# A change to a kernel

A Trainium2 kernel in Tile for eight cores. Each change is traced through the code before it is run; then its result is given, and at the end why.

## The inputs

From the reference program:

~~~python
D_MODEL = 1024
BATCH = 1
SEQ = 1024
DEPTH = 1
FOX_HEADS = 8
FOX_HEAD_DIM = 64
FOX_WIDTH = FOX_HEADS * FOX_HEAD_DIM
Q_BLOCK = 128
RWKV_HEADS = 8
RWKV_HEAD_DIM = 64
RWKV_WIDTH = RWKV_HEADS * RWKV_HEAD_DIM
DECAY_LORA = 64
AAA_LORA = 64
GATE_LORA = 128
LN_X_EPS = 64e-5
N_BRANCHES = 2
SHIFT_WIDTH = 3 * RWKV_WIDTH + DECAY_LORA + AAA_LORA + GATE_LORA
IN_SPLITS = [FOX_WIDTH, 2 * FOX_WIDTH, 3 * FOX_WIDTH, 3 * FOX_WIDTH + FOX_HEADS,
             3 * FOX_WIDTH + FOX_HEADS + SHIFT_WIDTH]
D_IN = 3 * FOX_WIDTH + FOX_HEADS + SHIFT_WIDTH + N_BRANCHES * D_MODEL
RWKV_SPLITS = [RWKV_WIDTH, 2 * RWKV_WIDTH, 3 * RWKV_WIDTH, 3 * RWKV_WIDTH + DECAY_LORA,
               3 * RWKV_WIDTH + DECAY_LORA + AAA_LORA]
N_GROUPS = 4
EXPERTS_PER_GROUP = 8
N_EXPERTS = N_GROUPS * EXPERTS_PER_GROUP
TOP_K = 2
D_EXPERT = 512
MOE_BLOCK = 128
NORM_EPS = 1e-6
kernel_name = 'fox_rwkv7_hmoe_adaln_block'
~~~

The reference program's inputs, by name, type and shape, before any split over the cores:

~~~text
x: bfloat16 [1, 1024, 1024]
c: bfloat16 [1, 1024]
ada_w: bfloat16 [1, 1024, 6144]
ada_b: bfloat16 [1, 6144]
norm1_g: bfloat16 [1, 1024]
w_in: bfloat16 [1, 1024, 5384]
fox_forget_b: bfloat16 [1, 8]
shift_mu: bfloat16 [1, 1792]
rwkv_w0: bfloat16 [1, 512]
rwkv_w2: bfloat16 [1, 64, 512]
rwkv_a0: bfloat16 [1, 512]
rwkv_a2: bfloat16 [1, 64, 512]
rwkv_g2: bfloat16 [1, 128, 512]
rwkv_k_k: bfloat16 [1, 512]
rwkv_k_a: bfloat16 [1, 512]
rwkv_r_k: bfloat16 [1, 8, 64]
ln_x_g: bfloat16 [1, 512]
ln_x_b: bfloat16 [1, 512]
w_out_fox: bfloat16 [1, 512, 1024]
w_out_rwkv: bfloat16 [1, 512, 1024]
w_o: bfloat16 [1, 1024, 1024]
norm2_g: bfloat16 [1, 1024]
router_group_w: bfloat16 [1, 1024, 4]
router_group_b: bfloat16 [1, 4]
router_expert_w: bfloat16 [1, 1024, 32]
router_expert_b: bfloat16 [1, 32]
exp_w1: bfloat16 [1, 32, 1024, 512]
exp_w3: bfloat16 [1, 32, 1024, 512]
exp_w2: bfloat16 [1, 32, 512, 1024]
final_g: bfloat16 [1024]
~~~

## The kernel

This version passes the check below. Parts that the changes do not touch are left out, as marked.

~~~python
import ml_dtypes
import numpy as np
from concourse import mybir, bass
F32 = mybir.dt.float32
BF = mybir.dt.bfloat16
F16 = mybir.dt.float16
I32 = mybir.dt.int32
U32 = mybir.dt.uint32
A = mybir.ActivationFunctionType
O = mybir.AluOpType
AX = mybir.AxisListType
RG = [list(range(8))]
# ... lines 13 to 35 left out
        self.pool, self.lo, self.hi, self.cur, self.top = pool, lo, hi, lo, lo
    def t(self, shape, dt, name):
        n = _SZ[dt]
        for s in shape[1:]:
            n *= s
        n = (n + 31) // 32 * 32
        off = self.cur
        self.cur += n
        self.top = max(self.top, self.cur)
        assert self.cur <= self.hi, (name, self.cur, self.hi)
        return self.pool.tile(list(shape), dt, name=name, offset=off)
    def reset(self, to=None):
# ... lines 48 to 61 left out
def kernel(tc, ins, outs):
    nc = tc.nc
    pid = nc.partition_id()
    V, S, G, T = nc.vector, nc.scalar, nc.gpsimd, nc.tensor
# ... lines 66 to 85 left out
    K = 1024
    with tc.sbuf_pool(name="sb", bufs=1) as pool, tc.psum_pool(name="psp", bufs=8) as pp:
        P = Arena(pool, 0, 54 * K + 512)
        EX = Arena(pool, 111 * K, 207 * K)
        Gr = Arena(pool, 54 * K + 512, 86 * K + 512)
        R1 = Arena(pool, 86 * K + 512, 135 * K)
        R2 = Arena(pool, 135 * K, 207 * K + 512)
        LGa = Arena(pool, 135 * K, 143 * K)
        FX = Arena(pool, 143 * K, 155 * K)
        FX2 = FX
        R2.cur = 155 * K
        def ps(shape, dt=F32, name="ps", tag="ps"):
            return pp.tile(list(shape), dt, name=name, tag=tag, bufs={"ps": 4, "fx": 3, "gt": 1}[tag])
# ... lines 99 to 101 left out
        ident = P.t([128, 128], F32, "ident")
# ... lines 103 to 142 left out
        def small_loads():
# ... lines 144 to 162 left out
            nc.sync.dma_start(out=rbias[:, 0:4], in_=ins["router_group_b"][0:1, :].to_broadcast([128, 4]))
            nc.sync.dma_start(out=rbias[:, 4:36], in_=ins["router_expert_b"][0:1, :].to_broadcast([128, 32]))
            nc.sync.dma_start(out=tid[:], in_=ttab[:, :])
        identb = P.t([128, 128], BF, "identb")
        identh = P.t([128, 128], F16, "identh")
        mhalf = P.t([128, 8], F32, "mhalf")
        V.memset(mhalf[:], -0.5)
        ones = P.t([128, 128], F32, "ones")
        V.memset(ones[:], 1.0)
# ... lines 172 to 179 left out
        Whi = R1.t([128, 8, 320], BF, "Whi")
        Wlo = R1.t([128, 8, 320], BF, "Wlo")
        WW = [Whi, Wlo]
        vw_off = R1.cur
        VW = R1.t([128, 8, 2, 65], BF, "VW")
        rsh = R1.t([128, 512], F32, "rsh")
        junk = FX.t([128, 1024], BF, "junk")
        FX.reset()
        def bcast(dst, col, terms, n):
            for c in range(n):
                for q in range(terms):
                    T.matmul(dst(c), col(c, q), identb[:], start=q == 0, stop=q == terms - 1)
        def split(dst, src, tmp):
            n = dst.shape[2]
            V.tensor_copy(dst[:, :, 0], src)
# ... lines 195 to 223 stand in the diff
                for h in range(2):
                    T.matmul(pst[h][:, c:c + 1], src[64 * h:64 * h + 64, c * 128:(c + 1) * 128], ones[64 * h:64 * h + 64, 0:1], start=True, stop=True)
            for h in range(2):
                V.tensor_copy(dst[:, 4 * h:4 * h + 4], pst[h][:])
        mod = P.t([128, 48], F32, "mod")
        sh1, sc1, gt1, sh2, sc2, gt2 = [mod[:, j * 8:(j + 1) * 8] for j in range(6)]
        cs = P.t([128, 8, 2], BF, "cs")
        def modpart(w, lo, n, nm, gated=()):
# ... lines 232 to 237 left out
            V.tensor_tensor(mine[:], mine[:], adab[:, lo:lo + n], O.add)
            for g in gated:
                V.tensor_copy(g, mine[:, 0:1])
            mod8 = P.t([128, 8, n], F32, "mod8" + nm)
            with tc.collective(replica_groups=RG, shared_outs=[mod8[:]], sems=1, stream="mod" + nm) as cc:
                (recv,) = cc.sems
                inc = cc.remote_dma_broadcast_einops(mod8[:], mine[:], remote_sem=recv, repeat="R p f -> S p R f")
# ... lines 245 to 250 stand in the diff
                if FL:
                    FL.pop(0)()
        with tc.manual_schedule(engines={ET.PE, ET.DVE, ET.Activation, ET.Pool}):
            csf = P.t([128, 8], F32, "csf")
            S.activation(csf[:], cT[:], A.Tanh, scale=0.5)
# ... lines 256 to 258 left out
            V.tensor_tensor(cs[:, :, 1], csf[:], cs[:, :, 0], O.subtract)
            V.tensor_copy(identb[:], ident[:])
            V.tensor_copy(identh[:], ident[:])
            mod8a = modpart(adaA, 0, 2, "A", [xst[i][:, 0:1] for i in range(1, 8)])
# ... lines 263 to 268 left out
            names = ["mur", "muk", "muv", "w0", "a0", "kk", "ka", "rk", "mwa", "mg"]
            pc = {n: prc[:, i:i + 1] for i, n in enumerate(names)}
            prx = P.t([128, 14], F32, "prx")
            V.tensor_scalar(prx[:, 0:10], prc[:, 0:10], -1.0, 1.0, O.mult, O.add)
            for i, n in enumerate(names):
                pc["1" + n] = prx[:, i:i + 1]
            V.tensor_scalar(prx[:, 10:13], prc[:, 3:7:1][:, 0:3], 0.5, None, O.mult)
            pc["hw0"], pc["ha0"] = prx[:, 10:11], prx[:, 11:12]
            V.tensor_scalar(prx[:, 12:13], prc[:, 6:7], 0.5, None, O.mult)
            V.tensor_scalar(prx[:, 13:14], prc[:, 6:7], -0.5, 1.0, O.mult, O.add)
            pc["hka"], pc["1hka"] = prx[:, 12:13], prx[:, 13:14]
# ... lines 280 to 293 left out
            for k in range(8):
                if k in (0, 3, 6):
                    S.activation(Whi[:, k, 0:128], Wraw[:, k, 0:128], A.Identity, scale=gs1[:, k:k + 1])
                else:
                    G.tensor_scalar(Whi[:, k, 0:128], Wraw[:, k, 0:128], gs1[:, k:k + 1], None, O.mult)
                V.scalar_tensor_tensor(Wlo[:, k, 0:128], Wraw[:, k, 0:128], gs1[:, k:k + 1], Whi[:, k, 0:128], O.mult, O.subtract)
                if k % 2 == 1:
                    xload(4 + k // 2)
            def scale_w(hi, lo, c0, c1, eng):
                n = c1 - c0
                f = qk[:, 0:8 * n].rearrange("p (k c) -> p k c", k=8)
                G.tensor_tensor(f, Wraw[:, :, c0:c1], gs1[:].unsqueeze(2).to_broadcast([128, 8, n]), O.mult)
                if eng is S:
                    S.copy(hi, f)
                else:
                    G.tensor_copy(hi, f)
                G.tensor_tensor(lo, f, hi, O.subtract)
            o_k = proj_hj(1)
            rstd = P.t([128, 8], F32, "rstd")
            V.tensor_scalar(rstd[:], ss[:], 1.0 / 1024, 1e-6, O.mult, O.add)
            G.tensor_tensor(rstd[:], rstd[:], mhalf[:, 0:8], O.pow)
            scale_w(Whi[:, :, 128:192], Wlo[:, :, 128:192], 128, 192, G)
            pb = ps([128, 4, 2], name="pb", tag="gt")
            bias = P.t([128, 4], F32, "bias")
# ... lines 318 to 323 left out
            rsq = P.t([128, 8, 3], BF, "rsq")
            tm8 = P.t([128, 8], F32, "tm8")
            split(rsq, rstd[:], tm8[:])
            V.tensor_reduce(bias[:], pb[:], AX.X, O.add)
# ... lines 328 to 333 stand in the diff
                bcast(lambda c: pr[:, c, :], lambda c, q: rsq[:, 4 * h + c, q:q + 1].to_broadcast([128, 128]), 3, 4)
                S.copy(rsb[:, h * 512:(h + 1) * 512], pr[:].rearrange("p c t -> p (c t)"))
                prs.append(pr)
            for h in range(2):
                S.copy(rsh[64 * h:64 * h + 64, :], prs[h][64 * h:64 * h + 64].rearrange("p c t -> p (c t)"))
            o_r = proj_hj(0)
            yo = FX2.t([128, 8, 129], F32, "yo")
            hts_off = P.cur
            hTs = P.t([128, 2, 8, 129], BF, "hTs")
            for k in range(8):
                V.scalar_tensor_tensor(yo[:, k, :], xTp[:, bass.ds(pid * 128 + (63 + 1024 * k), 129)], gs1[:, k:k + 1], rsp[:, bass.ds(pid * 128 + 15, 129)], O.mult, O.mult)
            for k in range(8):
                S.activation(hTs[:, 0, k, :], yo[:, k, :], A.Identity, bias=sh1[:, k:k + 1])
                V.scalar_tensor_tensor(hTs[:, 1, k, :], yo[:, k, :], sh1[:, k:k + 1], hTs[:, 0, k, :], O.add, O.subtract)
            plw = ps([128, 2, 129], name="plw")
            for j in range(2):
# ... lines 350 to 391 stand in the diff
            vf = P.t([128, 8, 65], F32, "vf")
            VH = P.t([128, 8, 2, 64], BF, "VH")
            def vproj_mm(lo, n):
                pv = ps([128, 3, 2, 65], name="pv", tag="fx")
                for i in range(n):
                    for k in range(8):
                        T.matmul(pv[:, i], xT[:, k, (lo + i) * 128:(lo + i + 1) * 128], VW[:, k], start=k == 0, stop=k == 7)
                return pv
            def vproj_ev(lo, n, pv):
                vs = vf[:, lo:lo + n, :]
                S.copy(vs, pv[:, 0:n, 0, :])
                V.tensor_tensor(vs, vs, pv[:, 0:n, 1, :], O.add)
# ... lines 404 to 419 stand in the diff
                    for h in range(2):
                        T.matmul(o[64 * h:64 * h + 64, :], lhs, LG[0][pr, 4 * h:4 * h + 4, q, :], start=q == 0, stop=q == 1)
# ... lines 422 to 435 stand in the diff
            Pp = R2.t([128, 512], F32, "Pp")
            kk_end = R2.cur
            bt = R2.t([128, 512], F32, "bt")
            kt = R2.t([128, 512], F32, "kt")
            AR = R2.t([128, 4, 2, 128], F32, "AR")
            Pend = P.t([128, 8], F32, "Pend")
            zf = P.t([128, 3, 8], F32, "zf")
            z, ab, lf = zf[:, 0, :], zf[:, 1, :], zf[:, 2, :]
            v4 = lambda t: t[:].rearrange("p (c t) -> p c t", c=4)
# ... lines 445 to 456 stand in the diff
                S.activation(Pp[:, hs], cl[:, hs], A.Exp, scale=-EH)
            def elementwise(c2):
                hs = slice(c2 * 256, c2 * 256 + 256)
                c4 = slice(2 * c2, 2 * c2 + 2)
                V.scalar_tensor_tensor(bt[:, hs], bt[:, hs], 0.5, iP[:, hs], O.mult, O.mult)
                V.scalar_tensor_tensor(AR[:, c4, 0, 1:128], v4(kk)[:, c4, 1:128], -1.0, v4(Pp)[:, c4, 0:127], O.mult, O.mult)
                V.tensor_scalar(AR[:, c4, 0, 0], v4(kk)[:, c4, 0], -1.0, None, O.mult)
                V.tensor_tensor(AR[:, c4, 1, :], v4(rr)[:, c4], v4(Pp)[:, c4], O.mult)
                V.tensor_tensor(kt[:, hs], kx[:, hs], iP[:, hs], O.mult)
            elementwise(0)
            elementwise(1)
            pe_ = v4(Pp)
            G.tensor_copy(Pend[0:64, 0:3], pe_[0:64, 0:3, 127])
            S.copy(Pend[64:128, 3:4], pe_[0:64, 3, 127:128])
            G.tensor_copy(Pend[64:128, 4:7], pe_[64:128, 0:3, 127])
            G.tensor_copy(mincl[:], C["mincl"])
            G.tensor_scalar(tmpB[:], rr[:], pc["rk"], None, O.mult)
            G.tensor_tensor(tmpB[:], tmpB[:], kx[:], O.mult)
            def qk_units():
                st = {}
                for h in range(2):
                    for k0 in range(0, 8, 2):
                        def u(h=h, k0=k0):
                            if k0 == 0:
                                st[h] = ps([128, 512], name="pqkj", tag="gt")
                            for k in (k0, k0 + 1):
                                for q in range(2):
                                    T.matmul(st[h][:], WW[q][:, k, 192:320], xT[:, k, h * 512:(h + 1) * 512], start=k == 0 and q == 0, stop=k == 7 and q == 1)
                            if k0 == 6:
# ... lines 486 to 495 stand in the diff
                w = Gr.t([128, 8, 512], BF, "wgt%d" % g4)
                if g4 < 2:
                    V.tensor_copy(w[:, 0, 0:1], LG[0][:, 0, 0, 0:1])
                nc.sync.dma_start(out=w[:], in_=wk[:, :, 3336 + 512 * g4:3848 + 512 * g4])
                wgt.append(w)
# ... lines 501 to 503 left out
            G.tensor_copy(zt[:, 0:1], LG[1][:, 0, 0, 0:1])
            G.memset(zt[:], 0.0)
            for h in range(2):
                nc.sync.dma_start(out=Yd[h][:, :].rearrange("(a p) c -> p a c", p=128), in_=zt[:].unsqueeze(1).to_broadcast([128, 9, 512]))
            R1.reset()
            TMa = R1.t([128, 8, 3, 64], F32, "TM")
            TM = [TMa[:, c] for c in range(8)]
            LTh = [R1.t([128, 4, 128], F16, "LTh%d" % h) for h in range(2)]
            LTl = [R1.t([128, 4, 128], F16, "LTl%d" % h) for h in range(2)]
            assert R1.cur <= xt_off
            R1.reset(vw_off)
            RHS = [R1.t([128, 4, 128], F32, "RHS%d" % h) for h in range(2)]
            RHb = [R1.t([128, 4, 128], BF, "RHb%d" % h) for h in range(2)]
# ... lines 517 to 523 stand in the diff
            ncb = FX.t([128, 1024], F32, "ncb")
            ncd = FX.t([128, 8, 128], F32, "ncd")
            qa_off = P.cur
# ... lines 527 to 531 left out
            def u_cum():
                pcu = ps([128, 2, 8], name="pcu", tag="fx")
                T.matmul(pcu[:, 0, :], mincl[:], lf, start=True, stop=True)
                T.matmul(pcu[:, 1, :], ones[:], lf, start=True, stop=True)
                V.memset(tot[:], 0.0)
                V.tensor_copy(tot[:, 1:8], pcu[:, 1, 0:7])
                V.tensor_tensor_scan(pre[:], ones[:, 0:8], tot[:], 0.0, O.mult, O.add)
                V.tensor_tensor(cum[:], pcu[:, 0, :], pre[:], O.add)
                V.tensor_scalar(cum[:], cum[:], -8.0, None, O.mult)
                split(cuq, cum[:], tm8[:])
            def u_ncb(h):
                pr = ps([128, 4, 128], name="prc", tag="fx")
                bcast(lambda c: pr[:, c, :], lambda c, q: cuq[:, 4 * h + c, q:q + 1].to_broadcast([128, 128]), 3, 4)
                S.copy(ncb[:, h * 512:(h + 1) * 512], pr[:].rearrange("p c t -> p (c t)"))
                G.tensor_tensor(ncd[:, 4 * h:4 * h + 4, :], ncb[:, h * 512:(h + 1) * 512].rearrange("p (c t) -> p c t", c=4), C["causal"].unsqueeze(1).to_broadcast([128, 4, 128]), O.add)
            def u_qka():
                G.tensor_scalar(qk[:], qk[:], bias[:, 3:4], None, O.add)
                G.tensor_copy(QA[0:64, :], qk[0:64, :])
                G.tensor_copy(KA[64:128, :], qk[64:128, :])
                G.tensor_tensor(QA[64:128, :], qk[0:64, :], QA[0:64, :], O.subtract)
# ... lines 552 to 557 stand in the diff
                for b, src in ((0, bt), (1, kt)):
                    for h in range(2):
                        T.matmul(p1[h][:, b], src[H2[h], sl], AR[H2[h], c], start=True, stop=True)
                ptm = [ps([128, 4, 64], name="ptm", tag="fx") for h in range(2)]
                for j, src in enumerate((bt[:, sl], kt[:, sl], vv[:, sl], AR[:, c, 0, :])):
                    for h in range(2):
                        T.transpose(ptm[h][:, j, :], src[H2[h]], ident[H2[h], H2[h]])
                for h in range(2):
                    cc_ = 4 * h + c
                    V.tensor_tensor(CMt[cc_][:].rearrange("p (b a) t -> p b a t", b=2), p1[h][:], mpair.unsqueeze(1).to_broadcast([128, 2, 2, 128]), O.mult)
                    S.copy(TM[cc_][:], ptm[h][:, 0:3, :])
                    S.copy(RHS[h][:, c, 0:64], ptm[h][:, 3, :])
                for h in range(2):
# ... lines 571 to 587 stand in the diff
                for g4 in range(4):
                    step = 2 if g4 < 2 else 1
                    for m0 in range(0, 4, step):
                        def u(g4=g4, m0=m0, step=step):
# ... lines 592 to 594 left out
                            for m in range(m0, m0 + step):
                                for k in range(8):
                                    wl = wgt[g4][:, k, m * 128:(m + 1) * 128]
                                    if g4 < 2:
                                        T.matmul(pgt[:, m, :], wl, hT16[:, k, :], start=k == 0, stop=k == 7)
# ... lines 600 to 602 left out
                            if m0 + step == 4:
                                gsl = gates[:, g4 * 4:g4 * 4 + 4, :]
                                S.activation(gsl, pgt[:], A.Tanh, scale=0.5)
                                G.tensor_scalar(gsl, gsl, 0.5, 0.5, O.mult, O.add)
# ... lines 607 to 611 left out
            def u_mod():
# ... lines 613 to 615 left out
                V.tensor_tensor(s2p[:, :, 1], sh2, s2p[:, :, 0], O.subtract)
# ... lines 617 to 619 left out
                prb = ps([128, 36], name="prb", tag="fx")
# ... lines 621 to 629 left out
                for n, j in (("gt1", 2), ("gs2", 4), ("sh2", 3), ("gt2", 5)):
                    rowt[n] = P.t([128, 1024], F32, "row" + n)
                    src = modd[8 * j:8 * j + 8, :].rearrange("a b -> (a b)").unsqueeze(0).to_broadcast([128, 1024])
                    nc.sync.dma_start(out=rowt[n][:], in_=src)
            R2c = R2.cur
            R2.cur = kk_off + 4 * K
            Nm = R2.t([128, 4, 64], F32, "Nm")
            G0 = R2.t([128, 8, 64], F32, "G0")
            QT = R2.t([128, 4, 128], F32, "QT")
            St = R2.t([128, 8, 64], F32, "St")
            Yt = R2.t([128, 8, 64], F32, "Yt")
            Ys = R2.t([128, 8, 64], F32, "Ys")
            gg = R2.t([128, 8, 64], F32, "gg")
            assert R2.cur <= kk_end
            R2.cur = R2c
            OT = R2.t([128, 8, 128], F32, "OT")
            gB = R2.t([128, 8, 64], F32, "gB")
            bst = P.t([128, 8], F32, "bst")
            bcv = lambda ap, n: ap.unsqueeze(1).to_broadcast([128, n, 64])
            def u_gg():
                pg = ps([128, 8, 64], name="pgg", tag="fx")
                for i in range(8):
                    for q in range(2):
                        T.matmul(pg[:, i, :], LG[1][:, i, q, :], g2s[:], start=q == 0, stop=q == 1)
                S.copy(gg[:], pg[:])
                tok_sum(bst, tmpB)
            def u_gb():
                G.tensor_tensor(gB[:], TMa[:, :, 2, :], bst[:].unsqueeze(2).to_broadcast([128, 8, 64]), O.mult)
                G.tensor_tensor(gB[:], gB[:], bcv(lbr[:], 8), O.add)
                G.tensor_tensor(gB[:], gB[:], gg[:], O.mult)
                G.tensor_tensor(gg[:], gg[:], bcv(lgr[:], 8), O.mult)
# ... lines 661 to 670 stand in the diff
            Zb = [R1.t([128, 4, 128], F16, "Zb%d" % h) for h in range(2)]
            bc4 = lambda ap: ap.unsqueeze(1).to_broadcast([128, 4, 128])
            idh = identh[:]
# ... lines 674 to 678 left out
            for lv in range(7):
                pzz = []
                for h in range(2):
                    pz_ = ps([128, 4, 128], name="pzt", tag="fx")
                    for c in range(4):
# ... lines 684 to 689 stand in the diff
                        for c in range(4):
                            T.matmul(pT[h][:, c, :], idh if lv == 0 else Xb[h][:, c, :], Zb[h][:, c, :], start=False, stop=True, skip_group_check=True)
                        S.copy(Tb[h][:], pT[h][:])
                    for c in range(4):
                        T.matmul(pX[h][:, c, :], Zb[h][:, c, :], idh if lv == 0 else Xb[h][:, c, :], start=False, stop=True, skip_group_check=True)
                    if h == 0:
                        V.tensor_copy(Xb[h][:], pX[h][:])
                    else:
                        S.copy(Xb[h][:], pX[h][:])
            WU = [R1.t([128, 4, 128], F32, "WU%d" % h) for h in range(2)]
            W0 = [R1.t([128, 4, 128], BF, "W0%d" % h) for h in range(2)]
            assert R1.cur <= xt_off + 16 * K
            for h in range(2):
                pw = ps([128, 4, 128], name="pw")
                for c in range(4):
                    T.matmul(pw[:, c, :], Xb[h][:, c, :], RHb[h][:, c, :], start=True, stop=True)
                S.copy(W0[h][:], pw[:])
                V.tensor_tensor(RHS[h][:], RHS[h][:], W0[h][:], O.subtract)
            fill(1)
            for h in range(2):
# ... lines 710 to 713 left out
                V.tensor_tensor(RHb[h][:], pl[:], RHS[h][:], O.add)
                fill(1)
            for h in range(2):
                pr2 = ps([128, 4, 128], name="pr2")
                for c in range(4):
                    T.matmul(pr2[:, c, :], Xb[h][:, c, :], RHb[h][:, c, :], start=True, stop=True)
                V.tensor_tensor(WU[h][:], pr2[:], W0[h][:], O.add)
                fill(1)
# ... lines 722 to 724 left out
            Pb = [pool.tile([128, 1024], BF, name="Pb%d" % i, offset=pb_off + 2 * K * i) for i in range(2)]
            PT = [R2.t([128, 8, 128], BF, "PT%d" % i) for i in range(2)]
            mx = P.t([128, 8, 4], F32, "mx")
            rs = P.t([128, 8, 2], F32, "rs")
            def foxA(i):
# ... lines 730 to 753 stand in the diff
                for k in range(i + 1):
                    T.transpose(tp[:, k, :], pbx[:, k * 128:(k + 1) * 128], identb[:])
                V.reciprocal(rs[:, i, 1:2], rs[:, i, 0:1])
                S.copy(ptx[:, 0:i + 1, :], tp[:, 0:i + 1, :])
            def foxC(i):
                ptx = PT[i % 2]
                po = ps([128, 2, 64], name="po", tag="fx")
                for k in range(i + 1):
                    T.matmul(po[:], ptx[:, k, :], VH[:, k], start=k == 0, stop=k == i)
# ... lines 763 to 769 stand in the diff
                    fox.append(lambda i=blocks[n_ - 1]: foxB(i))
                if n_ >= 2:
                    fox.append(lambda i=blocks[n_ - 2]: foxC(i))
            fox.append(lambda: foxB(0))
# ... lines 774 to 808 stand in the diff
                V.tensor_tensor(y_, py, yst[:, 0, sl].unsqueeze(2).to_broadcast([128, n, 64]), O.subtract)
                S.activation(q_, y_, A.Square)
                V.tensor_reduce(yst[:, 1, sl], q_, AX.X, O.add)
                V.tensor_scalar(yst[:, 1, sl], yst[:, 1, sl], 1.0 / 64, 64e-5, O.mult, O.add)
                G.tensor_tensor(yst[:, 2, sl], yst[:, 1, sl], mhalf[:, sl], O.pow)
            def gn2(lo, hi):
# ... lines 815 to 835 stand in the diff
            wof = Gr.t([128, 8, 1024], BF, "wof")
            nc.sync.dma_start(out=wof[0:64], in_=ins["w_out_fox"][0].rearrange("(h i) d -> i h d", i=64))
            nc.sync.dma_start(out=wof[64:128], in_=ins["w_out_rwkv"][0].rearrange("(h i) d -> i h d", i=64))
# ... lines 839 to 843 left out
            SND = pool.tile([128, 8, 2, 128], BF, name="SND", offset=qa_off)
            for h in range(2):
                pot = ps([128, 4, 128], name="pot")
                for c in range(4):
                    T.transpose(pot[:, c, :], OT[:, 4 * h + c, :], ident[:])
                S.copy(SND[:, 4 * h:4 * h + 4, 0, :], pot[:])
                V.tensor_tensor(SND[:, 4 * h:4 * h + 4, 1, :], pot[:], SND[:, 4 * h:4 * h + 4, 0, :], O.subtract)
        if DBG:
            sdf = pool.tile([128, 8, 128], F32, name="sdf", offset=88 * K)
            V.tensor_tensor(sdf[:], SND[:, :, 0, :], SND[:, :, 1, :], O.add)
            dump("SND", sdf[:], (128, 8, 128))
        RCV = pool.tile([128, 8, 2, 128], BF, name="RCV", offset=hts_off)
# ... lines 856 to 860 left out
        for e in range(4):
            w1s.append(EX.t([128, 8, 512], BF, "w1s%d" % e))
            w3s.append(EX.t([128, 8, 512], BF, "w3s%d" % e))
            w2e.append(EX.t([128, 4, 1024], BF, "w2e%d" % e))
# ... lines 865 to 980 left out
        slot = R1.t([128, 8, 4], F32, "slot")
# ... lines 982 to 1061 left out
        om = Gr.t([128, 1024], BF, "om")
# ... lines 1063 to 1075 left out
        with tc.collective(replica_groups=RG, shared_outs=[oall[:]], sems=1) as cc:
            (recv,) = cc.sems
            inc = cc.remote_dma_broadcast_einops(oall[:], om[:], remote_sem=recv, repeat="R p f -> S p R f")
# ... lines 1079 to 1082 left out
~~~

## The check

Each version is built for the chip and then run in the instruction-level simulator with its race detector on. The run must end, and the outputs must be finite and agree with the reference within bounds. A version can fail by a data race, a semaphore race, a deadlock, NaN or inf, wrong values, a read of memory that it has not written, or a refusal by the build. The simulator fills memory that was never written with NaN and refuses most reads of bytes that still belong to an earlier tile. Tile gives a tile its slot at its first write; tiles of one tag take their slots in the order in which the code first writes them, while other ready work may be reordered; a deadlock over slots is found when the kernel is built.

## Change 1, to the kernel above

~~~diff
--- before.py
+++ after.py
@@ -195,29 +195,33 @@
             for q in range(1, n):
                 V.tensor_tensor(tmp, src if q == 1 else tmp, dst[:, :, q - 1], O.subtract)
                 V.tensor_copy(dst[:, :, q], tmp)
-        def proj_hj(j):
+        def proj_hj(j, hook=None):
             o = ps([128, 512], name="pj")
             for k in range(8):
+                if k == 4 and hook:
+                    hook()
                 for q in range(2):
                     for h in range(2):
                         T.matmul(o[64 * h:64 * h + 64, :], WW[q][:, k, 64 * j:64 * j + 64], xT[:, k, h * 512:(h + 1) * 512],
                                  start=k == 0 and q == 0, stop=k == 7 and q == 1)
             return o
         pb_off = R2.cur
-        tmpA = R2.t([128, 512], F32, "tmpA")
-        qt = R2.t([128, 520], F32, "qt")
+        tmpA = [R2.t([128, 512], F32, "tmpA%d" % i) for i in range(2)]
+        qt = [R2.t([128, 520], F32, "qt%d" % i) for i in range(2)]
         tmpB = R2.t([128, 512], F32, "tmpB")
         rkv = [R2.t([128, 512], F32, "rkv%d" % j) for j in range(3)]
         rr, kx, vv = rkv
         kk_off = R2.cur
         qk = R2.t([128, 1024], F32, "qk")
         kk = R2.t([128, 512], F32, "kk")
-        def mix(j, o, m, om):
-            V.tensor_tensor(qt[:, 1:513], o[:], rsh[:], O.mult)
-            V.tensor_copy(qt[0:64, 0:1], nbias[0:64, j:j + 1])
-            V.tensor_copy(qt[64:128, 0:1], qt[0:64, 512:513])
-            S.activation(tmpA[:], qt[:, 0:512], A.Identity, scale=pc[m], bias=bias[:, j:j + 1])
-            V.scalar_tensor_tensor(rkv[j][:], qt[:, 1:513], pc[om], tmpA[:], O.mult, O.add)
+        def mix_a(j, o, m):
+            q, t = qt[j % 2], tmpA[j % 2]
+            V.tensor_tensor(q[:, 1:513], o[:], rsh[:], O.mult)
+            V.tensor_copy(q[0:64, 0:1], nbias[0:64, j:j + 1])
+            V.tensor_copy(q[64:128, 0:1], q[0:64, 512:513])
+            S.activation(t[:], q[:, 0:512], A.Identity, scale=pc[m], bias=bias[:, j:j + 1])
+        def mix_b(j, om):
+            V.scalar_tensor_tensor(rkv[j][:], qt[j % 2][:, 1:513], pc[om], tmpA[j % 2][:], O.mult, O.add)
         def tok_sum(dst, src, tag="fx"):
             pst = [ps([128, 4], name="pst%d" % h, tag=tag) for h in range(2)]
             for c in range(4):
@@ -245,6 +249,7 @@
                 cc.wait_inc(recv, inc, acquire=[mod8[:]])
             return mod8
         mincl = P.t([128, 128], F32, "mincl")
+        H2 = [slice(0, 64), slice(64, 128)]
         FL = []
         def fill(n=1):
             for _ in range(n):
@@ -328,6 +333,7 @@
             nbias = P.t([128, 4], F32, "nbias")
             V.tensor_scalar(nbias[:], bias[:], -1.0, None, O.mult)
             scale_w(VW[:, :, 0, :], VW[:, :, 1, :], 320, 385, G)
+            scale_w(Whi[:, :, 192:320], Wlo[:, :, 192:320], 192, 320, G)
             prs = []
             for h in range(2):
                 pr = ps([128, 4, 128], name="pr", tag="fx")
@@ -350,42 +356,61 @@
                 for q in range(2):
                     for k in range(8):
                         T.matmul(plw[:, j, :], Wraw[:, k, 386 + 128 * j:514 + 128 * j], hTs[:, q, k, :], start=k == 0 and q == 0, stop=k == 7 and q == 1)
-            mix(1, o_k, "muk", "1muk")
-            S.activation(kk[:], kx[:], A.Identity, scale=pc["kk"])
-            S.activation(tmpB[:], kk[:], A.Square)
-            o_v = proj_hj(2)
+            kst = P.t([128, 8], F32, "kst")
+            pst = []
+            def pst_mm():
+                for h in range(2):
+                    pst.append(ps([128, 4], name="pst%d" % h, tag="fx"))
+                for c in range(4):
+                    for h in range(2):
+                        T.matmul(pst[h][:, c:c + 1], tmpB[H2[h], c * 128:(c + 1) * 128], ones[H2[h], 0:1], start=True, stop=True)
             xl = FX2.t([128, 2, 128], F32, "xl")
             LM = [P.t([128, 2, 128], BF, "LM%d" % j) for j in range(2)]
-            for j, n in enumerate(("mwa", "mg")):
+            def lora_mix(j, n):
                 V.tensor_scalar(xl[:, j, :], plw[:, j, 0:128], pc[n], None, O.mult)
                 V.tensor_scalar(xl[:, j, 0:1], xl[:, j, 0:1], nf[:], None, O.mult)
                 V.scalar_tensor_tensor(xl[:, j, :], plw[:, j, 1:129], pc["1" + n], xl[:, j, :], O.mult, O.add)
-                if j == 0:
-                    S.activation(xl[0:64, 0, :], xl[0:64, 0, :], A.Tanh)
-                    S.copy(LM[0][:, 0, :], xl[:, 0, :])
-                    V.tensor_tensor(LM[0][:, 1, :], xl[:, 0, :], LM[0][:, 0, :], O.subtract)
+            def lora_hi(j):
+                S.copy(LM[j][:, 0, :], xl[:, j, :])
+            def lora_lo(j):
+                V.tensor_tensor(LM[j][:, 1, :], xl[:, j, :], LM[j][:, 0, :], O.subtract)
+            mix_a(1, o_k, "muk")
+            lora_mix(0, "mwa")
+            S.activation(xl[0:64, 0, :], xl[0:64, 0, :], A.Tanh)
+            lora_hi(0)
+            mix_b(1, "1muk")
+            S.activation(kk[:], kx[:], A.Identity, scale=pc["kk"])
+            S.activation(tmpB[:], kk[:], A.Square)
+            lora_lo(0)
+            lora_mix(1, "mg")
             S.activation(xl[:, 1, :], xl[:, 1, :], A.Tanh, scale=0.5)
+            mix_a(0, o_r, "mur")
             V.tensor_scalar(xl[:, 1, :], xl[:, 1, :], 0.5, 0.5, O.mult, O.add)
-            S.copy(LM[1][:, 0, :], xl[:, 1, :])
-            V.tensor_tensor(LM[1][:, 1, :], xl[:, 1, :], LM[1][:, 0, :], O.subtract)
+            lora_hi(1)
+            lora_lo(1)
             LG = [LGa.t([128, 8, 2, 128], BF, "LG%d" % j) for j in range(2)]
             with tc.collective(replica_groups=RG, shared_outs=[l[:] for l in LG], sems=2, stream="lora") as cc:
                 incs = [cc.remote_dma_broadcast_einops(LG[j][:].rearrange("p r q t -> p r (q t)"), LM[j][:].rearrange("p q t -> p (q t)"), remote_sem=cc.sems[j], repeat="R p f -> S p R f") for j in range(2)]
                 for j in range(2):
                     cc.wait_inc(cc.sems[j], incs[j], acquire=[LG[j][:]])
-            kst = P.t([128, 8], F32, "kst")
-            tok_sum(kst, tmpB)
+            o_v = proj_hj(2, pst_mm)
+            for h in range(2):
+                V.tensor_copy(kst[:, 4 * h:4 * h + 4], pst[h][:])
             V.tensor_scalar(kst[:], kst[:], 1e-24, None, O.max)
             G.tensor_tensor(kst[:], kst[:], mhalf[:, 0:8], O.pow)
-            mix(0, o_r, "mur", "1mur")
+            mix_b(0, "1mur")
             mod8b = modpart(adaB, 2, 4, "B")
+            hT16 = P.t([128, 8, 128], F16, "hT16")
+            for k in range(8):
+                G.tensor_scalar(hT16[:, k, :], yo[:, k, 1:129], sh1[:, k:k + 1], None, O.add)
             pvb = ps([128, 65], name="pvb", tag="gt")
             for k in range(8):
                 for q in range(2):
                     T.matmul(pvb[:], s1p[:, k, q:q + 1].to_broadcast([128, 128]), Wraw[:, k, 320:385], start=k == 0 and q == 0, stop=k == 7 and q == 1)
-            mix(2, o_v, "muv", "1muv")
+            mix_a(2, o_v, "muv")
             ksq = P.t([128, 8, 3], BF, "ksq")
             split(ksq, kst[:], tm8[:])
+            mix_b(2, "1muv")
             vbb = P.t([128, 65], F32, "vbb")
             V.tensor_copy(vbb[:], pvb[:])
             V.tensor_tensor(vbb[:, 64:65], vbb[:, 64:65], fb[:], O.add)
@@ -404,16 +429,6 @@
                 for i in range(lo, lo + n):
                     V.scalar_tensor_tensor(vf[:, i, :], vf[:, i, :], rstd[:, i:i + 1], vbb[:], O.mult, O.add)
             pv0 = vproj_mm(0, 3)
-            pkb = ps([128, 4, 128], name="pkb")
-            for h in range(2):
-                bcast(lambda c: pkb[64 * h:64 * h + 64, c, :], lambda c, q: ksq[:, 4 * h + c, q:q + 1].to_broadcast([128, 64]), 3, 4)
-            V.tensor_tensor(kk[:], kk[:], pkb[:].rearrange("p c t -> p (c t)"), O.mult)
-            scale_w(Whi[:, :, 192:320], Wlo[:, :, 192:320], 192, 320, S)
-            pv1 = vproj_mm(3, 3)
-            vproj_ev(0, 3, pv0)
-            hT16 = P.t([128, 8, 128], F16, "hT16")
-            for k in range(8):
-                G.tensor_scalar(hT16[:, k, :], yo[:, k, 1:129], sh1[:, k:k + 1], None, O.add)
             def lora2(lhs, pr):
                 o = ps([128, 512], name="l2")
                 for q in range(2):
@@ -422,14 +437,16 @@
                 return o
             pz = lora2(w2s[0:64, :], slice(0, 64))
             pa = lora2(w2s[64:128, :], slice(64, 128))
-            pv2 = vproj_mm(6, 2)
+            pkb = ps([128, 4, 128], name="pkb")
+            for h in range(2):
+                bcast(lambda c: pkb[64 * h:64 * h + 64, c, :], lambda c, q: ksq[:, 4 * h + c, q:q + 1].to_broadcast([128, 64]), 3, 4)
             lw = R2.t([128, 512], F32, "lw")
             ta = R2.t([128, 512], F32, "ta")
             t2 = R2.t([128, 512], F32, "t2")
             S.activation(lw[:], pz[:], A.Tanh, scale=0.5, bias=pc["hw0"])
             S.activation(ta[:], pa[:], A.Tanh, scale=0.5, bias=pc["ha0"])
             S.activation(t2[:], ta[:], A.Identity, scale=pc["hka"], bias=pc["1hka"])
-            vproj_ev(3, 3, pv1)
+            vproj_ev(0, 3, pv0)
             EH = float(np.exp(-0.5)) * 0.5
             cl = R2.t([128, 512], F32, "cl")
             iP = R2.t([128, 512], F32, "iP")
@@ -445,12 +462,11 @@
             for c in range(4):
                 cs_ = slice(c * 128, (c + 1) * 128)
                 V.tensor_tensor_scan(cl[:, cs_], ones[:], lw[:, cs_], 0.0, O.add, O.add)
-                if c == 1:
-                    V.scalar_tensor_tensor(bt[:], ta[:], 1.0, kk[:], O.add, O.mult)
+            V.tensor_tensor(kk[:], kk[:], pkb[:].rearrange("p c t -> p (c t)"), O.mult)
+            V.scalar_tensor_tensor(bt[:], ta[:], 1.0, kk[:], O.add, O.mult)
             V.tensor_tensor(kx[:], kx[:], t2[:], O.mult)
-            vproj_ev(6, 2, pv2)
-            V.tensor_copy(z, vf[:, :, 64])
-            V.scalar_tensor_tensor(ab, z, -1.0, z, O.mult, O.max)
+            pv1 = vproj_mm(3, 3)
+            pv2 = vproj_mm(6, 2)
             for c2 in range(2):
                 hs = slice(c2 * 256, c2 * 256 + 256)
                 S.activation(iP[:, hs], cl[:, hs], A.Exp, scale=EH)
@@ -486,10 +502,7 @@
                                 V.tensor_tensor(qk[:, h * 512:(h + 1) * 512], st[h][:], rsb[:, h * 512:(h + 1) * 512], O.mult)
                         yield u
             FL.extend(qk_units())
-            G.tensor_scalar(lf, z, 0.0, None, O.min)
-            fill(4)
-            S.activation(ab, ab, A.Exp, scale=-1.0)
-            S.activation(ab, ab, A.Ln, bias=1.0)
+            fill(2)
             wgt = []
             def load_gate(g4):
                 Gr.cur = Gr.lo + 8 * K * (g4 % 2)
@@ -517,7 +530,6 @@
             Gr.reset(Gr.lo + 16 * K)
             CMt = [Gr.t([128, 4, 128], F32, "CM%d" % c) for c in range(8)]
             mpair = cst[:, cnames.index("mstrict") * 128:(cnames.index("mincl") + 1) * 128].rearrange("p (a t) -> p a t", a=2)
-            H2 = [slice(0, 64), slice(64, 128)]
             cum = P.t([128, 8], F32, "cum")
             cuq = P.t([128, 8, 3], BF, "cuq")
             FX.reset()
@@ -552,6 +564,10 @@
             def u_qkb():
                 G.tensor_tensor(KB[:], qk[64:128, :], KA[64:128, :], O.subtract)
                 G.tensor_copy(KA[0:64, :], KA[64:128, :])
+            plk = ps([128, 2, 4, 64], name="plk", tag="fx")
+            def plk_mm(c):
+                for h in range(2):
+                    T.matmul(plk[:, h, c, :], CMt[4 * h + c][:, 2, :], TM[4 * h + c][:, 2, :], start=True, stop=True)
             for c in range(4):
                 sl = slice(c * 128, (c + 1) * 128)
                 p1 = [ps([128, 2, 2, 128], name="p1") for h in range(2)]
@@ -571,17 +587,24 @@
                     cc_ = 4 * h + c
                     S.copy(LTh[h][:, c, :], CMt[cc_][:, 0, :])
                     G.tensor_tensor(LTl[h][:, c, :], CMt[cc_][:, 0, :], LTh[h][:, c, :], O.subtract)
-                fill(1)
+                if c == 0:
+                    vproj_ev(3, 3, pv1)
+                if c == 1:
+                    vproj_ev(6, 2, pv2)
+                if c == 2:
+                    V.tensor_copy(z, vf[:, :, 64])
+                    V.scalar_tensor_tensor(ab, z, -1.0, z, O.mult, O.max)
+                fill(2)
+                if c > 0:
+                    plk_mm(c - 1)
+            S.activation(ab, ab, A.Exp, scale=-1.0)
+            S.activation(ab, ab, A.Ln, bias=1.0)
+            G.tensor_scalar(lf, z, 0.0, None, O.min)
             G.tensor_tensor(lf, lf, ab, O.subtract)
             fill(8)
+            plk_mm(3)
             u_qka()
             u_qkb()
-            for h in range(2):
-                plk = ps([128, 4, 64], name="plk", tag="fx")
-                for c in range(4):
-                    T.matmul(plk[:, c, :], CMt[4 * h + c][:, 2, :], TM[4 * h + c][:, 2, :], start=True, stop=True)
-                V.tensor_copy(RHS[h][:, :, 64:128], plk[:])
-                S.copy(RHb[h][:], RHS[h][:])
             gates = P.t([128, 16, 128], F32, "gates")
             def gate_units():
                 st = {}
@@ -661,10 +684,9 @@
             def u_vh():
                 G.tensor_copy(VH[:, :, 0, :], vf[:, :, 0:64])
                 G.tensor_tensor(VH[:, :, 1, :], vf[:, :, 0:64], VH[:, :, 0, :], O.subtract)
-            u_cum()
             u_vh()
             gu = list(gate_units())
-            FL.extend([gu[0], lambda: u_ncb(0), gu[1], lambda: u_ncb(1), u_mod, u_gg, gu[2], u_gb] + gu[3:])
+            FL.extend([lambda: (u_cum(), u_gg()), lambda: (gu[0](), u_gb()), lambda: u_ncb(0), gu[1], lambda: u_ncb(1), u_mod, gu[2], gu[3]] + gu[4:])
             R1.reset(xt_off)
             Tb = [R1.t([128, 4, 128], F16, "Tb%d" % h) for h in range(2)]
             Xb = [R1.t([128, 4, 128], F16, "Xb%d" % h) for h in range(2)]
@@ -684,6 +706,12 @@
                         T.matmul(pz_[:, c, :], LTh[h][:, c, :], idh if lv == 0 else Tb[h][:, c, :], start=True, stop=True)
                     pzz.append(pz_)
                     V.tensor_tensor(Zb[h][:], pz_[:], bc4(C["lm%d" % lv]), O.mult)
+                if lv == 0:
+                    for h in range(2):
+                        V.tensor_copy(RHS[h][:, :, 64:128], plk[:, h])
+                if lv == 1:
+                    for h in range(2):
+                        G.tensor_copy(RHb[h][:], RHS[h][:])
                 fill(1)
                 for h in range(2):
                     if lv < 6:
@@ -730,24 +758,19 @@
                 n = (i + 1) * 128
                 sx, pbx = Sx[i % 2], Pb[i % 2]
                 qs = slice(i * 128, n)
-                banks = []
+                init = 3e38
                 for b in range((n + 511) // 512):
                     w = min(512, n - b * 512)
-                    o = ps([128, 512], name="pqk", tag="fx")
+                    o = ps([128, 512], name="pqk", tag="ps")
                     T.matmul(o[:, 0:w], QA[:, qs], KA[:, b * 512:b * 512 + w], start=True, stop=False)
                     T.matmul(o[:, 0:w], QA[0:64, qs], KB[:, b * 512:b * 512 + w], start=False, stop=True)
                     lim = min(b * 512 + w, i * 128)
-                    if lim > b * 512:
-                        V.tensor_tensor_reduce(out=sx[:, b * 512:lim], in0=o[:, 0:lim - b * 512], in1=ncb[:, b * 512:lim], scale=0.125, scalar=-3e38,
-                                               op0=O.add, op1=O.max, accum_out=mx[:, i, b:b + 1])
-                        banks.append(b)
-                    if lim < b * 512 + w:
-                        V.tensor_tensor_reduce(out=sx[:, qs], in0=o[:, lim - b * 512:w], in1=ncd[:, i, :], scale=0.125, scalar=-3e38,
-                                               op0=O.add, op1=O.max, accum_out=mx[:, i, 2:3])
-                for b in banks:
-                    V.tensor_tensor(mx[:, i, 2:3], mx[:, i, 2:3], mx[:, i, b:b + 1], O.max)
-                V.tensor_scalar(mx[:, i, 3:4], mx[:, i, 2:3], -1.0, None, O.mult)
-                S.activation(pbx[:, 0:n], sx[:, 0:n], A.Exp, bias=mx[:, i, 3:4], accum_out=rs[:, i, 0:1])
+                    for lo, hi, c_ in ((b * 512, lim, ncb[:, b * 512:lim]), (max(lim, b * 512), b * 512 + w, ncd[:, i, :])):
+                        if hi > lo:
+                            V.tensor_tensor_reduce(out=sx[:, lo:hi], in0=o[:, lo - b * 512:hi - b * 512], in1=c_, scale=-0.125, scalar=init,
+                                                   op0=O.add, op1=O.min, accum_out=mx[:, i, b + (2 if hi > i * 128 else 0):b + (3 if hi > i * 128 else 1)])
+                            init = mx[:, i, b + (2 if hi > i * 128 else 0):b + (3 if hi > i * 128 else 1)]
+                S.activation(pbx[:, 0:n], sx[:, 0:n], A.Exp, bias=init, scale=-1.0, accum_out=rs[:, i, 0:1])
             def foxB(i):
                 pbx, ptx = Pb[i % 2], PT[i % 2]
                 tp = ps([128, 8, 128], BF, "tpp", tag="fx")
@@ -763,7 +786,7 @@
                 S.activation(OT[:, i, 0:64], po[:, 0, :], A.Identity, scale=rs[:, i, 1:2])
                 V.scalar_tensor_tensor(OT[:, i, 0:64], po[:, 1, :], rs[:, i, 1:2], OT[:, i, 0:64], O.mult, O.add)
             fox = []
-            blocks = list(range(7, -1, -1))
+            blocks = [7, 6, 5, 4, 3, 2, 1, 0]
             for n_, i in enumerate(blocks):
                 fox.append(lambda i=i: foxA(i))
                 if n_ >= 1:
@@ -774,35 +797,43 @@
             fox.append(lambda: foxC(1))
             fox.append(lambda: foxC(0))
             pn = ps([128, 4, 64], name="pn")
-            pq = ps([128, 4, 128], name="pq")
-            for c in range(4):
-                for h in range(2):
-                    T.matmul(pn[H2[h], c, :], WU[h][:, c, 0:64], TM[4 * h + c][:, 0, :], start=True, stop=True)
-                for h in range(2):
-                    T.matmul(pq[H2[h], c, :], WU[h][:, c, 0:64], CMt[4 * h + c][:, 1, :], start=True, stop=True)
-            for h in range(2):
-                V.tensor_tensor(Nm[H2[h]], pn[H2[h]], ident[H2[h], H2[h]].unsqueeze(1).to_broadcast([64, 4, 64]), O.add)
             pgs = ps([128, 8, 64], name="pgs")
-            for c in (0, 4, 1, 5, 2, 6, 3):
+            def drive(c):
                 o = pgs[H2[(c + 1) // 4], c, :]
                 T.matmul(o, TM[c][:, 0, :], WU[c // 4][:, c % 4, 64:128], start=True, stop=False)
                 T.matmul(o, TM[c][:, 1, :], TM[c][:, 2, :], start=False, stop=True)
-            for op, lo, hi in ((H2[0], 0, 3), (H2[1], 3, 7)):
+            def g0(op, lo, hi):
                 V.tensor_tensor(G0[op, lo:hi, :], pgs[op, lo:hi, :], Pend[op, lo:hi].unsqueeze(2).to_broadcast([64, hi - lo, 64]), O.mult)
+            def nmat(h):
+                for c in range(4):
+                    T.matmul(pn[H2[h], c, :], WU[h][:, c, 0:64], TM[4 * h + c][:, 0, :], start=True, stop=True)
+                V.tensor_tensor(Nm[H2[h]], pn[H2[h]], ident[H2[h], H2[h]].unsqueeze(1).to_broadcast([64, 4, 64]), O.add)
+            def qmat(h):
+                pq = ps([128, 4, 128], name="pq", tag="fx")
+                for c in range(4):
+                    T.matmul(pq[H2[h], c, :], WU[h][:, c, 0:64], CMt[4 * h + c][:, 1, :], start=True, stop=True)
+                V.tensor_tensor(QT[H2[h]], pq[H2[h]], AR[H2[h], :, 1, :], O.add)
+            for c in range(3):
+                drive(c)
+            g0(H2[0], 0, 3)
             V.tensor_copy(St[0:64, 1, :], G0[0:64, 0, :])
-            V.tensor_tensor(QT[:], pq[:], AR[:, :, 1, :], O.add)
-            FL.extend(fox)
+            nmat(0)
             yst = P.t([128, 3, 8], F32, "yst")
-            pY = [ps([128, 4, 64], name="pY%d" % h) for h in range(2)]
+            pY = ps([128, 8, 64], name="pY")
             def readout(c):
                 h = c // 4
-                T.matmul(pY[h][:, c % 4, :], CMt[c][:, 1, :], WU[h][:, c % 4, 64:128], start=True, stop=False)
-                T.matmul(pY[h][:, c % 4, :], CMt[c][:, 3, :], TM[c][:, 2, :], start=False, stop=c == 0)
+                T.matmul(pY[:, c, :], CMt[c][:, 1, :], WU[h][:, c % 4, 64:128], start=True, stop=False)
+                T.matmul(pY[:, c, :], CMt[c][:, 3, :], TM[c][:, 2, :], start=False, stop=c == 0)
                 if c > 0:
-                    T.matmul(pY[h][:, c % 4, :], QT[H2[h], c % 4, :], St[H2[h], c, :], start=False, stop=True)
+                    T.matmul(pY[:, c, :], QT[H2[h], c % 4, :], St[H2[h], c, :], start=False, stop=True)
+            def step(c):
+                op = H2[(c + 1) // 4]
+                pch = ps([128, 64], name="pch", tag="fx")
+                T.matmul(pch[op, :], Nm[H2[c // 4], c % 4, :], St[H2[c // 4], c, :], start=True, stop=True)
+                V.scalar_tensor_tensor(St[op, c + 1, :], pch[op, :], Pend[op, c:c + 1], G0[op, c, :], O.mult, O.add)
             def gn1(lo, hi):
                 n = hi - lo
-                py = pY[lo // 4][:, lo % 4:lo % 4 + n, :]
+                py = pY[:, lo:hi, :]
                 y_, q_, sl = Yt[:, lo:hi, :], Ys[:, lo:hi, :], slice(lo, hi)
                 V.tensor_reduce(yst[:, 0, sl], py, AX.X, O.add)
                 V.tensor_scalar(yst[:, 0, sl], yst[:, 0, sl], 1.0 / 64, None, O.mult)
@@ -815,21 +846,37 @@
                 for c in range(lo, hi):
                     V.scalar_tensor_tensor(Yt[:, c, :], Yt[:, c, :], yst[:, 2, c:c + 1], gg[:, c, :], O.mult, O.mult)
                 V.tensor_tensor(OT[:, lo:hi, 64:128], Yt[:, lo:hi, :], gB[:, lo:hi, :], O.add)
-            for c in range(8):
-                h = c // 4
-                if 0 < c < 7:
-                    op = H2[(c + 1) // 4]
-                    pch = ps([128, 64], name="pch", tag="ps")
-                    T.matmul(pch[op, :], Nm[H2[h], c % 4, :], St[H2[h], c, :], start=True, stop=True)
-                    V.scalar_tensor_tensor(St[op, c + 1, :], pch[op, :], Pend[op, c:c + 1], G0[op, c, :], O.mult, O.add)
-                readout(c)
-                if c == 4:
-                    gn1(0, 4)
-                if c == 6:
-                    gn2(0, 4)
-                fill(2)
+            step(1)
+            drive(3)
+            for c in range(4, 7):
+                drive(c)
+            g0(H2[1], 3, 7)
+            step(2)
+            nmat(1)
+            FL.extend(fox)
+            fill(1)
+            step(3)
+            qmat(0)
+            readout(0)
+            readout(1)
+            fill(1)
+            step(4)
+            qmat(1)
+            readout(2)
+            readout(3)
+            fill(1)
+            step(5)
+            gn1(0, 4)
+            readout(4)
+            fill(2)
+            step(6)
+            readout(5)
+            fill(2)
+            readout(6)
+            readout(7)
+            gn2(0, 4)
             gn1(4, 8)
-            fill(2)
+            fill(4)
             gn2(4, 8)
             fill(len(FL))
             Gr.reset()
~~~

### Trace

1. The diff, in order.
 - `proj_hj` gains a hook. `tmpA` and `qt` become pairs in R2, and `mix` splits into `mix_a` and `mix_b`.
 - `H2` moves up. `scale_w` of columns 192:320 moves earlier, through `qk` into `Whi`/`Wlo`.
 - The LoRA mix is reordered. `pst` (two banks of tag fx) is written inside `proj_hj(2)`. `hT16` moves up.
 - `pkb` moves after `lora2`. `vproj_mm(3,3)` and `vproj_mm(6,2)` (tag fx) move after the scans, and their `vproj_ev` calls move into the `for c in range(4)` loop.
 - `z`, `ab`, `lf` move later. `plk` becomes one fx bank filled across the loop and read at level 0.
 - `u_cum` becomes a filler unit.
 - `foxA` moves to tag ps with a chained minimum. The state pass is split into `drive`, `g0`, `nmat`, `qmat`, `step`, and `pY` becomes one bank.

2. R2 space: does the added 2048 + 2080 = 4128 bytes fit? The limit is 207.5K minus 155K = 53760 bytes. The printed tiles are: `tmpA` 4096, `qt` 4160, `tmpB` 2048, `rkv` 6144, `qk` 4096, `kk` 2048, which gives 22592. `lw`, `ta`, `t2`, `cl`, `iP`, `Pp` add 12288, giving 34880. `bt` and `kt` bring 38976, `AR` 43072, `OT` 47168, `gB` 49216, `PT` 53312. That leaves 448 bytes. The lines that place `Sx` are left out. The printed sum fits. The overlay `Nm` to `gg` takes 13312 bytes from `kk`, while `kk` through `Pp` holds 14336, so its assert holds.

3. `mix_a`/`mix_b`: does one index overwrite another's data? j=1 uses pair 1, and j=0 and j=2 use pair 0. `mix_b(0, "1mur")` stands before `mix_a(2, o_v, "muv")`, so pair 0 is consumed first. The same `pc[m]` and `bias[:, j:j+1]` serve. Closed.

4. The hook: `pst_mm` reads `tmpB`, written by `S.activation(tmpB[:], kk[:], A.Square)` earlier in the code. At k=4 it opens two fx banks, and `V.tensor_copy(kst...)` frees them right after `proj_hj(2)`. The interleaved matmuls go to banks other than `pj`; the Trainium skill's PSUM page says a first matmul clears written bits only in its own bank and the quadrants written, so `pj` keeps its sums. Tag ps at that point: `o_r`, `plw`, `o_k` are drained by `mix_a` and `lora_mix` before `o_v`. Closed.

5. Early `scale_w` to 192:320: `proj_hj(0..2)` reads columns 0:192, and `qk_units` reads 192:320 later. `qk` is a scratch whose next writer is the `qk_units` evacuation. No clash.

6. Slots of tag fx around the chunk loop. `ps` gives `{"ps": 4, "fx": 3, "gt": 1}`. `pv0` is read by `vproj_ev(0, 3, pv0)` before the scans and leaves. Then `pv1 = vproj_mm(3, 3)` and `pv2 = vproj_mm(6, 2)` are written, each `ps([128, 3, 2, 65], name="pv", tag="fx")`, 1560 bytes and therefore one bank each. Two of three fx banks are held. `fill(2)` runs two `qk_units`, which use tag gt and leave fx alone.

7. Trip c=0 of the loop. `p1` takes two ps banks. `ptm = [ps([128, 4, 64], name="ptm", tag="fx") for h in range(2)]` needs two fx banks. The first transpose, j=0 and h=0, takes the third and last bank. The second transpose, j=0 and h=1, needs a fourth. Which tile can leave? `pv1` leaves after `vproj_ev(3, 3, pv1)`, `pv2` after `vproj_ev(6, 2, pv2)`, and `ptm[0]` after `S.copy(TM[cc_][:], ptm[h][:, 0:3, :])` and `S.copy(RHS[h][:, c, 0:64], ptm[h][:, 3, :])` for h=0.

8. Could `ptm[0]` leave by itself? Its transposes for j=1, 2, 3 come after the j=0, h=1 transpose in the tensor stream, since the loop runs j outside and h inside. So `ptm[0]` is not finished while TensorE waits for `ptm[1]`'s bank, and its readers cannot run.

9. Could `pv1` leave? Its readers, `S.copy(vs, pv[:, 0:n, 0, :])` and the add on VectorE, are written under `if c == 0: vproj_ev(3, 3, pv1)`, after the evacuation loop over h. The scalar stream meets `S.copy(TM[0], ptm[0])` and `S.copy(TM[4], ptm[1])` first, and both need the transposes that are stuck. A scheduler free to hoist the `pv1` copy would break the cycle, because that copy depends only on `pv1`. However, all of this is inside `with tc.manual_schedule(engines={ET.PE, ET.DVE, ET.Activation, ET.Pool})`, which names both ScalarE and VectorE; by its name it keeps the code's order on those engines, and the hand-placed `fill` calls are built on that. The Trainium skill's PSUM page makes ScalarE's and VectorE's queues strict FIFO, so the chip does not reorder them either. `pv2` is read one trip later still.

10. The cycle is then: TensorE's `ptm[1]` write waits for an fx bank; the bank waits for ScalarE's copy of `pv1`; that copy stands behind ScalarE's copies of `ptm`; those wait for TensorE. Before the change, `vproj_ev(3, 3, pv1)` and `vproj_ev(6, 2, pv2)` both stood before the loop, so two `ptm` tiles fitted in three banks.

11. Later trips, briefly. At c=1, `pv2` plus two `ptm` make three, and `plk_mm(0)` comes after both `vproj_ev(6, 2, pv2)` and the `ptm` copies. At c=2 and c=3, `plk` plus two `ptm` make three. At level 0, `plk` plus two `pzt` make three, and `V.tensor_copy(RHS[h][:, :, 64:128], plk[:, h])` stands before `fill(1)`. Only trip 0 exceeds the count.

12. `RHS` and `RHb`: `RHb` is filled at level 1 by `G.tensor_copy` from `RHS`, SBUF to SBUF, which is legal for GpSimd, and is read after the seven levels. Closed.

13. `foxA`: `scale=-0.125` with `O.min` gives minus the maximum score. `Exp` with `scale=-1.0, bias=init` gives exp(s − max). Columns run over b = 0, 1 and b+2 = 2, 3 of four. The first block starts from 3e38. Values hold.

14. State pass: `drive` before `g0`, `g0` before `St`, `nmat(0)` before `step(1)`, `nmat(1)` before `step(4)`, `qmat(0)` before `readout(1)`, `qmat(1)` before `readout(4)`, whose `QT` lies in partitions 64:128. `pY` groups open and close one after another in a single bank. `pn`, `pgs` and `pY` leave one ps bank, and `pn` and `pgs` are drained before the first `foxA`. Nothing found.

15. The one finding is a shortage of one fx bank at c=0. It rests on the code order being kept on TensorE and ScalarE; if that holds, it is met on every schedule and found when the kernel is built, ahead of any value. The forecast is a deadlock over slots.

Verdict before the run: it deadlocks (chance of passing: 20 in 100).

### Result

The version deadlocked.

~~~text
concourse.bass_interp.DeadlockException: Deadlock detected!
Tile RCV_2081 (needed by I-2083, InstRemoteDMABroadcastHostgenTriggerAnt from kernel.py::903) is waiting for a slot of tag 'offset=7392 bytes=4096 bufs=1 align_bytes=32' of pool 'sb' (bufs=1); live tiles on the bytes of that tag's free slots: hTs_557.
Tile wgt2_1376 (needed by I-1377, InstDMACopy from kernel.py::512) is waiting for a slot of tag 'offset=55808 bytes=8192 bufs=1 align_bytes=32' of pool 'sb' (bufs=1); all of that tag's slots are held by wgt0_941.
Tile wgt3_1590 (needed by I-1591, InstDMACopy from kernel.py::512) is waiting for a slot of tag 'offset=64000 bytes=8192 bufs=1 align_bytes=32' of pool 'sb' (bufs=1); all of that tag's slots are held by wgt1_944.
Tile ptm_986 (needed by I-988, InstMatmult from kernel.py::580) is waiting for a slot of tag 'fx' of pool 'psp' (bufs=3); all of that tag's slots are held by ptm_985, pv_870, pv_895.
If the tiles on a line above must be live at the same time, raise bufs= for their tag or give some of them another tag.
If tiles on the same bytes must be live at the same time, give one of them other bytes, for example with offset= or a larger ring window.
Core 0, ins I-989, InstMatmult from kernel.py::580 deadlocked waiting for instruction I-988, InstMatmult from kernel.py::580 to start in instruction I-989
Core 0, ins I-990, InstMatmult from kernel.py::580 deadlocked waiting for instruction I-989, InstMatmult from kernel.py::580 to start in instruction I-990
Core 0, ins I-993, InstMatmult from kernel.py::580 deadlocked waiting for instruction I-991, InstMatmult from kernels/tile_own_6
~~~

## Trying a fix

Step 10's cycle is confirmed: at line 580 ptm_986 lacks an fx bank beside ptm_985, pv_870 (pv1) and pv_895 (pv2). Moving `vproj_ev(3, 3, pv1)` below the transposes caused it. One bank must be freed before `ptm`; evacuating pv1 there keeps pv2's delay.

~~~diff
--- before.py
+++ after.py
@@ -575,4 +575,6 @@
                     for h in range(2):
                         T.matmul(p1[h][:, b], src[H2[h], sl], AR[H2[h], c], start=True, stop=True)
+                if c == 0:
+                    vproj_ev(3, 3, pv1)
                 ptm = [ps([128, 4, 64], name="ptm", tag="fx") for h in range(2)]
                 for j, src in enumerate((bt[:, sl], kt[:, sl], vv[:, sl], AR[:, c, 0, :])):
@@ -588,6 +590,4 @@
                     S.copy(LTh[h][:, c, :], CMt[cc_][:, 0, :])
                     G.tensor_tensor(LTl[h][:, c, :], CMt[cc_][:, 0, :], LTh[h][:, c, :], O.subtract)
-                if c == 0:
-                    vproj_ev(3, 3, pv1)
                 if c == 1:
                     vproj_ev(6, 2, pv2)
~~~

With pv1 read before the transposes, trip 0 holds pv2 and two ptm, exactly three fx banks. Trip 1 holds the same until one of the three has been read out, then `plk` takes its bank. Later trips and level 0 also peak at three. No space is added. The RCV and wgt waits should clear with the stall. Left-out placements or a value fault in the reordered state pass could still show, but the printed lines give none. Chance of passing: 82 in 100.

The patched version passed the check.

The run confirms that reading `pv1` before the trip's transposes is enough; the patched version was not run on a chip. The patch cures the fault for the check. It gives up only the delay of `pv1` past trip 0's copies. "One bank must be freed before `ptm`" is too strict: a bank is needed only before `ptm[1]`'s first write.

## Why change 1 failed

The rule, from the code and the message, is that tiles of one tag that live together may not exceed the tag's slots, and a slot returns only after its tile's last read or write. Before the change, both `pv` evacuations stood ahead of the chunk loop, so its first trip needed two `fx` slots of three.

On a chip. The build stops while the instructions are being ordered, so no program exists and nothing reaches a chip.

The trace in hindsight. The forecast was right. Step 7 decided it with "needs a fourth", and step 8 closes `ptm[0]` as a way out. Step 9 rests on a guess about what `manual_schedule` does ("by its name"); the message settles that the `pv` reads were not hoisted. Step 2 leaves `Sx` to left-out lines, yet its printed sum recounts to 53312 of 53760 bytes. The patched version keeps the rest of the change, so its result clears steps 3 to 5 and 12 to 14 within this check. It also bears out step 11's count at c=1, since `pv2` is still read there.

To carry over. When a hand-ordered kernel moves a tile's last read past the first writes of other tiles of its tag, count that tag's live slots at each of those writes against `bufs`, and see whether the reads that would free a slot stand behind the stalled instruction or behind one that waits for it.
